# A change to a kernel

A Trainium2 kernel in Tile for eight cores. Each change is traced through the code before it is run; then its result is given, and at the end why.

## The inputs

From the reference program:

~~~python
D_MODEL = 1024
BATCH = 1
SEQ = 256
DEPTH = 1
D_MIX = D_MODEL
D_POOL = D_MIX // 2
POOL_WINDOWS = (2, 4, 8, 16)
N_POOL_GROUPS = len(POOL_WINDOWS)
POOL_GROUP = D_POOL // N_POOL_GROUPS
D_ATTN = D_MIX - D_POOL
HEAD_DIM = 64
N_HEADS = D_ATTN // HEAD_DIM
DILATED_PATTERNS = ((128, 1), (512, 4), (2048, 16))
Q_BLOCK = 128
N_EXPERTS = 32
TOP_K = 4
D_EXPERT = D_MODEL
SWIGLU_LIMIT = 7.0
SWIGLU_ALPHA = 1.702
EPS = 1e-5
NEG_INF = -1e30
kernel_name = 'hybrid_pool_dilated_attn_moe'
_drawn_inputs = setup_float32
def setup_float32(seed: int = 0) -> dict:
    key = jax.random.key(0)
    ks = jax.random.split(key, 14)
    f32 = jnp.float32
    d_in = D_POOL + 3 * D_ATTN
    nrm = lambda k, shape, scale: jax.random.normal(k, shape, f32) * scale
    return {
        'x': nrm(ks[0], (BATCH, SEQ, D_MODEL), 1.0),
        'g_mix': 1.0 + nrm(ks[1], (DEPTH, D_MODEL), 0.02),
        'w_in': nrm(ks[2], (DEPTH, D_MODEL, d_in), D_MODEL ** -0.5),
        'w_pool': nrm(ks[3], (DEPTH, N_POOL_GROUPS, POOL_GROUP, POOL_GROUP), POOL_GROUP ** -0.5),
        'pool_scale': 1.0 + nrm(ks[4], (DEPTH, D_POOL), 0.02),
        'w_out': nrm(ks[5], (DEPTH, D_MIX, D_MODEL), D_MIX ** -0.5),
        'g_ffn': 1.0 + nrm(ks[6], (DEPTH, D_MODEL), 0.02),
        'w_router': nrm(ks[7], (DEPTH, D_MODEL, N_EXPERTS), D_MODEL ** -0.5),
        'b_router': nrm(ks[8], (DEPTH, N_EXPERTS), 0.01),
        'w_gu': nrm(ks[9], (DEPTH, N_EXPERTS, D_MODEL, 2 * D_EXPERT), D_MODEL ** -0.5),
        'b_gu': nrm(ks[10], (DEPTH, N_EXPERTS, 2 * D_EXPERT), 0.01),
        'w_down': nrm(ks[11], (DEPTH, N_EXPERTS, D_EXPERT, D_MODEL), D_EXPERT ** -0.5),
        'b_down': nrm(ks[12], (DEPTH, N_EXPERTS, D_MODEL), 0.01),
        'g_final': 1.0 + nrm(ks[13], (D_MODEL,), 0.02),
    }
def setup_float32(seed=0):
    import zlib
    import numpy as np
    out = dict(_drawn_inputs(seed))
    spreads = {}
    factors = {'b_gu': 8.0, 'b_down': 8.0, 'g_final': 2.745}
    for name, (base, spread) in spreads.items():
        noise = np.random.default_rng([zlib.crc32(name.encode()), seed]).standard_normal(out[name].shape)
        drawn = base * np.exp(spread * noise) if base else spread * noise
        out[name] = __import__('jax').numpy.asarray(drawn.astype(out[name].dtype))
    for name, factor in factors.items():
        out[name] = (out[name] * factor).astype(out[name].dtype)
    return out
def setup_inputs():
    return {k: jnp.asarray(v).astype(jnp.bfloat16) for k, v in setup_float32(0).items()}
~~~

## The kernel

This version passes the check below.

~~~python
import numpy as np
import ml_dtypes
import concourse.bass as bass
import concourse.tile as tile
from concourse import mybir
BF = mybir.dt.bfloat16
F32 = mybir.dt.float32
ALU = mybir.AluOpType
ACTF = mybir.ActivationFunctionType
AX = mybir.AxisListType
I32 = mybir.dt.int32
EPS = 1e-5
C = 64
NB = 256 // C
NE = 4
PACE = 3
PACE_FROM, PACE_TO = 3, 22
HALF_FROM, HALF_TO = 0, 0
D = 1024
CA = 768
LAST_DOWN = ((0, 512, 0, 4), (0, 512, 4, 8), (512, CA, 0, 4), (512, CA, 4, 8), (CA, D, 0, 4), (CA, D, 4, 6), (CA, D, 6, 8))
AB = ("core_a", "core_b")
A8 = ("core_a", "core_b", "hbm")
GROUPS = [list(range(8))]
def input_shard_spec():
    return {
        "w_pool": (None, AB, "hbm", None),
        "pool_scale": (None, AB),
        "w_gu": (None, A8, None, None),
        "b_gu": (None, A8, None),
        "w_down": (None, A8, None, None),
        "b_down": (None, A8, None),
    }
def _bf(a):
    return np.ascontiguousarray(a.astype(ml_dtypes.bfloat16))
def _consts():
    p = np.arange(128)
    selx = np.zeros((128, 4, 2, 32))
    for j in range(4):
        for i in range(2):
            for pp in range(16):
                selx[(j // 2) * 16 + pp, j, i, i * 16 + pp] = 1
    band = np.zeros((8, 128, 384))
    for c in range(8):
        w = (2, 4, 8, 16)[c // 2]
        b = np.zeros((256, 256))
        for tt in range(256):
            s = max(tt + 1 - w, 0)
            b[s : tt + 1, tt] = 1.0 / (tt + 1 - s)
            b[tt, tt] -= 1.0
        band[c, :, 0:256] = b[0:128, :]
        band[c, :, 256:384] = b[128:256, 128:256]
    oh = np.zeros((32, 512 + 128 + 256))
    for j in range(8):
        oh[j, j * C : (j + 1) * C] = 1
    for q in range(4):
        oh[q, 512:640] = p // 16 % 4 == q
    oh[:, 640:] = selx.reshape(128, 256)[0:32]
    return _bf(band.reshape(1024, 384)), _bf(oh)
def kernel(tc, ins, outs):
    nc = tc.nc
    out = outs[0]
    band_np, oh_np = _consts()
    band_d = nc.inline_tensor(band_np, name="bandtab")
    oh_d = nc.inline_tensor(oh_np, name="ohtab")
    pid_sp = nc.sync.partition_id()
    pid_dve = nc.vector.partition_id()
    x = ins["x"][0]
    w_in = ins["w_in"][0]
    w_out = ins["w_out"][0]
    w_gu = ins["w_gu"][0]
    w_down = ins["w_down"][0]
    import contextlib
    with contextlib.ExitStack() as st:
        pool = lambda name, **k: st.enter_context(tc.tile_pool(name=name, **k))
        const = pool("const", bufs=1)
        wpool = pool("wts", bufs=1)
        x1h = const.tile([32, 2, D], BF, name="x1h")
        blk = const.tile([128, 128], F32, name="blk")
        hxf = const.tile([128, 2, D // 2 + 32], F32, name="hxf")
        hx = hxf[:].bitcast(BF)
        nhalf = const.tile([128, 2], F32, name="nhalf")
        ident = const.tile([128, 128], BF, name="ident")
        ones = const.tile([128, 128], BF, name="ones")
        upper = const.tile([128, 128], BF, name="upper")
        iota_t = const.tile([128, 256], F32, name="iota_t")
        s1 = contextlib.ExitStack()
        ph = s1.enter_context(tc.tile_pool(name="ph1", bufs=1))
        gv = ph.tile([17, 128], BF, name="gv")
        x_sb = ph.tile([128, 2, D], BF, name="x_sb")
        nc.sync.dma_start(out=x_sb[:, 0, :], in_=x[0:128, :])
        nc.scalar.dma_start(out=x_sb[:, 1, :], in_=x[128:256, :])
        w_in_sb = ph.tile([128, 8, 4, 64], BF, name="w_in_sb")
        wsrc = w_in.rearrange("(k p) (r c) -> p k r c", p=128, r=4)
        for r in (1, 2, 0, 3):
            nc.sync.dma_start(out=w_in_sb[:, :, r, :], in_=wsrc[:, :, r, bass.ds(pid_sp * 64, 64)])
        nc.scalar.dma_start(out=gv[0:8, :], in_=ins["g_mix"][0].rearrange("(k p) -> k p", p=128))
        nc.scalar.dma_start(out=gv[8:16, :], in_=ins["g_ffn"][0].rearrange("(k p) -> k p", p=128))
        nc.scalar.dma_start(out=gv[16:17, :], in_=ins["pool_scale"][:, :])
        wo_sb = ph.tile([128, 2, D], BF, name="wo_sb")
        band_grp = nc.sync.snap(pid_sp >> 1)
        nc.gpsimd.memset(ones[:], 1.0)
        nc.gpsimd.affine_select(out=ident[:], in_=ones[:], pattern=[[-1, 128]], compare_op=ALU.is_equal, fill=0.0, base=0, channel_multiplier=1)
        dist = ph.tile([128, 384], I32, name="dist")
        nc.gpsimd.iota(dist[:, 0:128], pattern=[[-1, 128]], base=0, channel_multiplier=1)
        nc.gpsimd.iota(dist[:, 128:384], pattern=[[-1, 256]], base=128, channel_multiplier=1)
        nc.gpsimd.memset(nhalf[:], -0.5)
        onesf = ph.tile([128, 128], F32, name="onesf")
        nc.gpsimd.memset(onesf[:], 1.0)
        cnt0 = ph.tile([128, 384], BF, name="cnt0")
        nc.vector.tensor_scalar(out=cnt0[:], in0=dist[:], scalar1=128.0, scalar2=None, op0=ALU.is_le)
        for m in (3, 15):
            dm = ph.tile([128, 384], I32, name=f"dm{m}")
            nc.vector.tensor_scalar(out=dm[:], in0=dist[:], scalar1=m, scalar2=None, op0=ALU.bitwise_and)
            cm = ph.tile([128, 384], BF, name=f"cm{m}")
            nc.vector.scalar_tensor_tensor(out=cm[:], in0=dm[:], scalar=0.0, in1=cnt0[:], op0=ALU.is_equal, op1=ALU.add)
            cnt0 = cm
        seen = ph.tile([128, 384], BF, name="seen")
        nc.vector.scalar_tensor_tensor(out=seen[:], in0=dist[:], scalar=0.0, in1=cnt0[:], op0=ALU.is_ge, op1=ALU.mult)
        mneg = ph.tile([128, 384], BF, name="mneg")
        nc.vector.tensor_scalar(out=mneg[:], in0=seen[:], scalar1=0.0, scalar2=-1e30, op0=ALU.is_equal, op1=ALU.mult)
        wchunks, wdmas = [0], []
        def wload(src, shape, name):
            t = wpool.tile(shape, BF, name=name, tag="w", bufs=28)
            parts = [(t[:], src)]
            wchunks[0] += 1
            if HALF_FROM <= wchunks[0] < HALF_TO:
                m = shape[1] // 2
                parts = [(t[:, 0:m], src[:, 0:m]), (t[:, m:], src[:, m:])]
            for o_, i_ in parts:
                d = nc.sync.dma_start(out=o_, in_=i_)
                n = len(wdmas)
                if PACE_FROM <= n < PACE_TO:
                    tc.add_manual_dep(
                        d.ins,
                        wdmas[n - PACE].ins.name,
                        mybir.DependencyInfo(mybir.DependencyClass.Sync, mybir.DependencyReason.DATA),
                        reason="keep the DMA queue short",
                    )
                wdmas.append(d)
            return t
        wgu_t, wd_t = [], []
        for e in range(NE):
            src = w_gu[e].rearrange("(k p) f -> p k f", p=128)
            ch = []
            for h in range(8):
                ch.append(wload(src[:, h, :], [128, 2 * D], f"wgu{e}_{h}"))
                if e == 0 and h == 1:
                    nc.sync.dma_start(out=wo_sb[:, 0, :], in_=w_out[bass.ds(band_grp * 128, 128), :])
                    nc.sync.dma_start(out=wo_sb[0:64, 1, :], in_=w_out[bass.ds(512 + pid_sp * 64, 64), :])
                    band = ph.tile([128, 384], BF, name="band")
                    nc.sync.dma_start(out=band[:], in_=band_d[bass.ds(pid_sp * 128, 128), :])
                    xm = ph.tile([32, D], BF, name="xm")
                    for a in range(2):
                        nc.sync.dma_start(out=xm[a * 16 : (a + 1) * 16, :], in_=x[bass.ds(a * 128 + pid_sp * 16, 16), :])
            wgu_t.append(ch)
            src = w_down[e].rearrange("(k p) f -> p k f", p=128)
            ch = []
            if e < NE - 1:
                for h in range(4):
                    ch.append(wload(src[:, 2 * h : 2 * h + 2, :], [128, 2, D], f"wd{e}_{h}"))
            else:
                for c0, c1_, k0, k1 in LAST_DOWN:
                    ch.append(wload(src[:, k0:k1, c0:c1_], [128, k1 - k0, c1_ - c0], f"wd{e}_{c0}_{k0}"))
            wd_t.append(ch)
        wp_sb = ph.tile([64, 128], BF, name="wp_sb")
        wr_sb = ph.tile([128, 8, 32], BF, name="wr_sb")
        gw = ph.tile([128, 8], BF, name="gw")
        br_sb = ph.tile([32, 32], BF, name="br_sb")
        bgu = const.tile([8, NE, 2, 128], BF, name="bgu")
        bdn = const.tile([NE, D], BF, name="bdn")
        oh = const.tile([32, 896], BF, name="oh")
        g4 = const.tile([4, 256], BF, name="g4")
        gfin = const.tile([128, 256], BF, name="gfin")
        def small_loads():
            nc.gpsimd.dma_start(out=wp_sb[:], in_=ins["w_pool"][0, 0])
            nc.gpsimd.dma_start(out=wr_sb[:], in_=ins["w_router"][0].rearrange("(p k) e -> p k e", k=8))
            nc.gpsimd.dma_start(out=gw[:], in_=ins["g_ffn"][0].rearrange("(p k) -> p k", k=8))
            nc.gpsimd.dma_start(out=br_sb[:], in_=ins["b_router"][0:1, :].to_broadcast([32, 32]))
            nc.gpsimd.dma_start(out=bgu[:], in_=ins["b_gu"][0].rearrange("e (g j f) -> j e g f", g=2, j=8))
            nc.gpsimd.dma_start(out=bdn[:], in_=ins["b_down"][0])
            nc.gpsimd.dma_start(out=oh[:], in_=oh_d[:, :])
            nc.gpsimd.dma_start(out=g4[:], in_=ins["g_final"][:].rearrange("(q c) -> q c", q=4))
            nc.gpsimd.affine_select(out=upper[:], in_=ones[:], pattern=[[1, 128]], compare_op=ALU.is_gt, fill=0.0, base=0, channel_multiplier=-1)
            nc.gpsimd.iota(iota_t[:], pattern=[[1, 256]], base=1, channel_multiplier=0, allow_small_or_imprecise_dtypes=True)
            d16 = ph.tile([128, 128], I32, name="d16")
            nc.gpsimd.iota(d16[:], pattern=[[-1, 128]], base=128, channel_multiplier=1)
            m16 = ph.tile([128, 128], I32, name="m16")
            nc.vector.tensor_scalar(out=m16[:], in0=d16[:], scalar1=15, scalar2=None, op0=ALU.bitwise_and)
            nc.gpsimd.memset(sel_t[:], 0.0)
            nc.gpsimd.memset(blk[:], 0.0)
            for o_ in (0, 48):
                nc.vector.tensor_scalar(out=sel_t[:, o_ : o_ + 16], in0=m16[:, 0:16], scalar1=0.0, scalar2=None, op0=ALU.is_equal)
            for o_ in (0, 64):
                nc.vector.tensor_scalar(out=blk[o_ : o_ + 64, o_ : o_ + 64], in0=m16[o_ : o_ + 64, o_ : o_ + 64], scalar1=0.0, scalar2=None, op0=ALU.is_equal)
        ident = ident[:]
        sel_t = const.tile([128, 64], BF, name="sel_t")
        sel = sel_t[:]
        selx = oh[:, 640:896].rearrange("p (j i c) -> p j i c", j=4, i=2)
        with s1:
            ps = s1.enter_context(tc.tile_pool(name="ps1", bufs=1, space=bass.MemoryType.PSUM))
            gv_ps = ps.tile([128, 32], BF, name="gv_ps", tag="pm")
            nc.tensor.transpose(gv_ps[:, 0:17], gv[:, :], ident[0:17, 0:17])
            gcol = const.tile([128, 17], F32, name="gcol")
            nc.vector.tensor_copy(out=gcol[:], in_=gv_ps[:, 0:17])
            ss = ph.tile([128, 2], F32, name="ss")
            junk0 = ph.tile([128, D], BF, name="junk0", tag="junk0")
            junk1 = ph.tile([128, D], BF, name="junk1", tag="junk1")
            nc.scalar.activation(out=junk0[:], in_=x_sb[:, 0, :], func=ACTF.Square, scale=1.0 / 32, accum_out=ss[:, 0:1])
            nc.vector.scalar_tensor_tensor(out=junk1[:], in0=x_sb[:, 1, :], scalar=1.0 / D, in1=x_sb[:, 1, :], op0=ALU.mult, op1=ALU.mult, accum_out=ss[:, 1:2])
            rstd = ph.tile([128, 2], F32, name="rstd")
            nc.vector.tensor_scalar(out=ss[:], in0=ss[:], scalar1=EPS, scalar2=None, op0=ALU.add)
            nc.gpsimd.tensor_tensor(out=rstd[:], in0=ss[:], in1=nhalf[:, 0:2], op=ALU.pow)
            xT = ph.tile([128, 8, 256], BF, name="xT")
            for kk in range(2):
                pt = ps.tile([128, 4, 256], BF, name=f"pt{kk}", tag=f"pt{kk}")
                for k4 in range(4):
                    k = kk * 4 + k4
                    for a in range(2):
                        nc.tensor.transpose(pt[:, k4, a * 128 : (a + 1) * 128], x_sb[:, a, k * 128 : (k + 1) * 128], ident)
                for k4 in range(4):
                    k = kk * 4 + k4
                    if k4 % 2 == 0:
                        nc.scalar.activation(out=xT[:, k, :], in_=pt[:, k4, :], func=ACTF.Copy, scale=gcol[:, k : k + 1])
                    else:
                        nc.vector.tensor_scalar(out=xT[:, k, :], in0=pt[:, k4, :], scalar1=gcol[:, k : k + 1], scalar2=None, op0=ALU.mult)
            dg = ph.tile([128, 2, 128], F32, name="dg")
            for a in range(2):
                nc.gpsimd.tensor_scalar(out=dg[:, a, :], in0=ident, scalar1=rstd[:, a : a + 1], scalar2=None, op0=ALU.mult)
            small_loads()
            wrg = ph.tile([128, 8, 32], F32, name="wrg")
            nc.gpsimd.tensor_tensor(out=wrg[:], in0=wr_sb[:], in1=gw[:].unsqueeze(2).to_broadcast([128, 8, 32]), op=ALU.mult)
            rb_ps = ps.tile([128, 256], F32, name="rb_ps", tag="pm2")
            nc.tensor.matmul(rb_ps[:], lhsT=onesf[:], rhs=dg[:].rearrange("p a t -> p (a t)"), start=True, stop=True)
            rb = ph.tile([128, 256], F32, name="rb")
            nc.scalar.copy(out=rb[:], in_=rb_ps[:])
            qk_ps = ps.tile([128, 256], F32, name="qk_ps", tag="qk")
            for k in range(8):
                nc.tensor.matmul(qk_ps[:], lhsT=w_in_sb[:, k, 1:3, :], rhs=xT[:, k, :], start=(k == 0), stop=(k == 7))
            uv_ps = ps.tile([128, 2, 128], F32, name="uv_ps", tag="uv")
            for a in range(2):
                for k in range(8):
                    nc.tensor.matmul(uv_ps[:, a, :].rearrange("p (r c) -> p r c", r=2), lhsT=xT[:, k, a * 128 : (a + 1) * 128], rhs=w_in_sb[:, k, 0:4:3, :], start=(k == 0), stop=(k == 7))
            qT = ph.tile([64, 256], BF, name="qT")
            kT = ph.tile([64, 256], BF, name="kT")
            nc.vector.scalar_tensor_tensor(out=qT[:], in0=qk_ps[0:64, :], scalar=0.125, in1=rb[0:64, :], op0=ALU.mult, op1=ALU.mult)
            nc.vector.tensor_tensor(out=kT[:], in0=qk_ps[64:128, :], in1=rb[64:128, :], op=ALU.mult)
            uv = ph.tile([128, 2, 128], BF, name="uv")
            for a in range(2):
                nc.scalar.activation(out=uv[:, a, :], in_=uv_ps[:, a, :], func=ACTF.Copy, scale=rstd[:, a : a + 1])
            s_ps = ps.tile([128, 384], F32, name="s_ps", tag="sps")
            nc.tensor.matmul(s_ps[:], lhsT=ident, rhs=mneg[:], start=True, stop=False)
            nc.tensor.matmul(s_ps[:, 0:128], lhsT=qT[:, 0:128], rhs=kT[:, 0:128], start=False, stop=False)
            nc.tensor.matmul(s_ps[:, 128:384], lhsT=qT[:, 128:256], rhs=kT[:, :], start=False, stop=True)
            nm = ph.tile([128, 2], F32, name="nm")
            l = ph.tile([128, 2], F32, name="l")
            p = ph.tile([128, 384], F32, name="p")
            pc = ph.tile([128, 384], F32, name="pc")
            pn = ph.tile([128, 384], BF, name="pn")
            rng = [(0, 128), (128, 384)]
            for a, (lo_, hi_) in enumerate(rng):
                nc.vector.tensor_reduce(out=nm[:, a : a + 1], in_=s_ps[:, lo_:hi_], axis=AX.X, op=ALU.max, negate=True)
                nc.scalar.activation(out=p[:, lo_:hi_], in_=s_ps[:, lo_:hi_], func=ACTF.Exp, bias=nm[:, a : a + 1], scale=1.0)
                nc.vector.scalar_tensor_tensor(out=pc[:, lo_:hi_], in0=p[:, lo_:hi_], scalar=1.0, in1=seen[:, lo_:hi_], op0=ALU.mult, op1=ALU.mult, accum_out=l[:, a : a + 1])
                nc.vector.reciprocal(out=l[:, a : a + 1], in_=l[:, a : a + 1])
                nc.vector.tensor_scalar(out=pn[:, lo_:hi_], in0=pc[:, lo_:hi_], scalar1=l[:, a : a + 1], scalar2=None, op0=ALU.mult)
            pT_ps = ps.tile([128, 384], BF, name="pT_ps", tag="pt0")
            for b in range(3):
                nc.tensor.transpose(pT_ps[:, b * 128 : (b + 1) * 128], pn[:, b * 128 : (b + 1) * 128], ident)
            pT = ph.tile([128, 384], BF, name="pT")
            nc.vector.tensor_copy(out=pT[:], in_=pT_ps[:])
            o_ps = ps.tile([64, 256], F32, name="o_ps", tag="pm")
            nc.tensor.matmul(o_ps[:], lhsT=uv[:, 0, 64:128], rhs=pT[:, 0:256], start=True, stop=False)
            nc.tensor.matmul(o_ps[:, 128:256], lhsT=uv[:, 1, 64:128], rhs=pT[:, 256:384], start=False, stop=True)
            oT = ph.tile([64, 256], BF, name="oT")
            nc.vector.tensor_copy(out=oT[:], in_=o_ps[:])
            pl_ps = ps.tile([64, 256], F32, name="pl_ps", tag="pm2")
            nc.tensor.matmul(pl_ps[:], lhsT=uv[:, 0, 0:64], rhs=band[:, 0:256], start=True, stop=False)
            nc.tensor.matmul(pl_ps[:, 128:256], lhsT=uv[:, 1, 0:64], rhs=band[:, 256:384], start=False, stop=True)
            plT = ph.tile([64, 256], BF, name="plT")
            nc.scalar.copy(out=plT[:], in_=pl_ps[:])
            yp_ps = ps.tile([128, 256], F32, name="yp_ps", tag="pm2")
            nc.tensor.matmul(yp_ps[:], lhsT=wp_sb[:], rhs=plT[:], start=True, stop=True)
            ypT = ph.tile([128, 256], BF, name="ypT")
            nc.scalar.activation(out=ypT[:], in_=yp_ps[:], func=ACTF.Copy, scale=gcol[:, 16:17])
            xmT_ps = ps.tile([128, 8, 32], BF, name="xmT_ps", tag="pm")
            for k in range(8):
                nc.tensor.transpose(xmT_ps[:, k, :], xm[:].rearrange("t (p k) -> t k p", k=8)[:, k, :], ident[0:32, 0:32])
            xmT = ph.tile([128, 8, 32], F32, name="xmT")
            nc.vector.tensor_copy(out=xmT[:], in_=xmT_ps[:])
            part = ph.tile([128, 2, D], BF, name="part")
            tags = ["qk", "uv", "sps", "pt1"]
            for a in range(2):
                for h in range(2):
                    pp = ps.tile([128, 512], F32, name=f"pp{a}{h}", tag=tags[a * 2 + h])
                    nc.tensor.matmul(pp[:], lhsT=ypT[:, a * 128 : (a + 1) * 128], rhs=wo_sb[:, 0, h * 512 : (h + 1) * 512], start=True, stop=False)
                    nc.tensor.matmul(pp[:], lhsT=oT[:, a * 128 : (a + 1) * 128], rhs=wo_sb[0:64, 1, h * 512 : (h + 1) * 512], start=False, stop=True)
                    if h == 0:
                        nc.vector.tensor_copy(out=part[:, a, h * 512 : (h + 1) * 512], in_=pp[:])
                    else:
                        nc.scalar.copy(out=part[:, a, h * 512 : (h + 1) * 512], in_=pp[:])
            recv = ph.tile([128, 2, D], BF, name="recv")
            with tc.collective(replica_groups=GROUPS, shared_outs=[recv[:]], sems=1) as cc:
                (sm,) = cc.sems
                inc = cc.remote_dma_broadcast_einops(recv[:], part[:], remote_sem=sm, rearrange="R (S p) a c -> S (R p) a c")
                cc.wait_inc(sm, inc, acquire=[recv[:]])
            x1_ps = [ps.tile([32, 512], F32, name=f"x1_ps{h}", tag=("qk", "uv")[h]) for h in range(2)]
            x1T_ps = ps.tile([128, 8, 32], F32, name="x1T_ps", tag="pm")
            for k in range(8):
                for a in range(2):
                    nc.tensor.matmul(x1T_ps[:, k, :], lhsT=recv[:, a, :].rearrange("t (p k) -> t k p", k=8)[:, k, :], rhs=sel[:, a * 32 : (a + 1) * 32], start=(a == 0), stop=(a == 1))
            x1T = ph.tile([128, 8, 32], F32, name="x1T")
            nc.vector.tensor_tensor(out=x1T[:], in0=x1T_ps[:], in1=xmT[:], op=ALU.add)
            sq = ph.tile([128, 8, 32], F32, name="sq")
            nc.scalar.activation(out=sq[:], in_=x1T[:], func=ACTF.Square, scale=1.0 / 32)
            lg_ps = ps.tile([32, 64], F32, name="lg_ps", tag="pm2")
            for k in range(8):
                nc.tensor.matmul(lg_ps[:, 0:32], lhsT=x1T[:, k, :], rhs=wrg[:, k, :], start=(k == 0), stop=(k == 7))
            for k in range(8):
                nc.tensor.matmul(lg_ps[:, 32:33], lhsT=sq[:, k, :], rhs=onesf[:, 0:1], start=(k == 0), stop=(k == 7))
            for h in range(2):
                hs = slice(h * 512, (h + 1) * 512)
                nc.tensor.matmul(x1_ps[h][:], lhsT=ident[0:32, 0:32], rhs=xm[:, hs], start=True, stop=False)
                for a in range(2):
                    nc.tensor.matmul(x1_ps[h][:], lhsT=sel[:, a * 32 : (a + 1) * 32], rhs=recv[:, a, hs], start=False, stop=(a == 1))
            r2 = ph.tile([32, 1], F32, name="r2")
            nc.vector.tensor_scalar(out=r2[:], in0=lg_ps[:, 32:33], scalar1=EPS, scalar2=None, op0=ALU.add)
            nc.gpsimd.tensor_tensor(out=r2[:], in0=r2[:], in1=nhalf[0:32, 0:1], op=ALU.pow)
            hrowf = ph.tile([32, D // 2 + 32], F32, name="hrowf")
            hrow = hrowf[:].bitcast(BF)
            nc.scalar.activation(out=hrow[:, 0:512], in_=x1_ps[0][:], func=ACTF.Copy, scale=r2[:, 0:1])
            lg = ph.tile([32, 32], F32, name="lg")
            nc.vector.scalar_tensor_tensor(out=lg[:], in0=lg_ps[:, 0:32], scalar=r2[:, 0:1], in1=br_sb[:], op0=ALU.mult, op1=ALU.add)
            m8 = ph.tile([32, 8], F32, name="m8")
            nc.vector.max(out=m8[:], in_=lg[:])
            nm2 = ph.tile([32, 1], F32, name="nm2")
            nc.vector.tensor_scalar(out=nm2[:], in0=m8[:, 0:1], scalar1=-1.0, scalar2=None, op0=ALU.mult)
            eg = ph.tile([32, 32], F32, name="eg")
            nc.scalar.activation(out=eg[:], in_=lg[:], func=ACTF.Exp, bias=nm2[:, 0:1], scale=1.0)
            nc.scalar.activation(out=hrow[:, 512:1024], in_=x1_ps[1][:], func=ACTF.Copy, scale=r2[:, 0:1])
            em = ph.tile([32, 32], F32, name="em")
            sm4 = ph.tile([32, 1], F32, name="sm4")
            nc.vector.scalar_tensor_tensor(out=em[:], in0=lg[:], scalar=m8[:, 3:4], in1=eg[:], op0=ALU.is_ge, op1=ALU.mult, accum_out=sm4[:])
            nc.vector.reciprocal(out=sm4[:], in_=sm4[:])
            rowi = nc.vector.tensor_scalar(out=hrowf[:, D // 2 :], in0=em[:], scalar1=sm4[:, 0:1], scalar2=None, op0=ALU.mult)
            for h in range(2):
                hs = slice(h * 512, (h + 1) * 512)
                xi = nc.vector.tensor_copy(out=x1h[:, 0, hs], in_=x1_ps[h][:])
                tc.add_manual_dep(xi.ins, rowi.ins.name, mybir.DependencyInfo(mybir.DependencyClass.Sync, mybir.DependencyReason.DATA), reason="after the row that is sent")
                nc.vector.tensor_tensor(out=x1h[:, 1, hs], in0=x1_ps[h][:], in1=x1h[:, 0, hs], op=ALU.subtract)
            with tc.collective(replica_groups=GROUPS, shared_outs=[hxf[:]], sems=1) as cc:
                (sm,) = cc.sems
                inc = cc.remote_dma_broadcast_einops(hxf[:], hrowf[:], remote_sem=sm, repeat="R (a p) c -> S (R p) a c", sizes={"a": 2})
                cc.wait_inc(sm, inc, acquire=[hxf[:]])
        mo = pool("moe", bufs=1)
        pm = pool("pmoe", bufs=1, space=bass.MemoryType.PSUM)
        cmb = mo.tile([128, 2, NE], F32, name="cmb")
        nc.vector.tensor_copy(out=cmb[:], in_=hxf[:, :, bass.ds(D // 2 + pid_dve * NE, NE)])
        msk = mo.tile([128, 2, NE], BF, name="msk")
        nc.vector.tensor_scalar(out=msk[:], in0=cmb[:], scalar1=0.0, scalar2=None, op0=ALU.is_gt)
        pos_ps = pm.tile([128, 2, NE], F32, name="pos_ps", tag="G")
        nc.tensor.matmul(pos_ps[:], lhsT=upper[:], rhs=msk[:], start=True, stop=False)
        nc.tensor.matmul(pos_ps[:, 1, :], lhsT=ones[:], rhs=msk[:, 0, :], start=False, stop=True)
        posm = mo.tile([128, 2, NE], F32, name="posm")
        nc.vector.scalar_tensor_tensor(out=posm[:], in0=pos_ps[:], scalar=1.0, in1=msk[:], op0=ALU.add, op1=ALU.mult)
        P = mo.tile([128, 2, NE, C], BF, name="P")
        for a in range(2):
            for e in range(NE):
                nc.vector.tensor_scalar(out=P[:, a, e, :], in0=iota_t[:, 0:C], scalar1=posm[:, a, e : e + 1], scalar2=None, op0=ALU.is_equal)
        cnt_ps = pm.tile([128, NE], F32, name="cnt_ps", tag="L")
        for a in range(2):
            nc.tensor.matmul(cnt_ps[:], lhsT=ones[:], rhs=msk[:, a, :], start=(a == 0), stop=(a == 1))
        cnt_i = const.tile([1, NE], I32, name="cnt_i")
        nc.vector.tensor_scalar(out=cnt_i[:], in0=cnt_ps[0:1, :], scalar1=float(C), scalar2=1.0, op0=ALU.min, op1=ALU.max)
        cnt_r = const.tile([1, NE], I32, name="cnt_r")
        nc.vector.tensor_copy(out=cnt_r[:], in_=cnt_ps[0:1, :])
        cnt_m = const.tile([1, 1], I32, name="cnt_m")
        nc.vector.tensor_reduce(out=cnt_m[:], in_=cnt_ps[0:1, :], axis=AX.X, op=ALU.max)
        cmb16 = mo.tile([128, 2, NE], BF, name="cmb16")
        nc.vector.tensor_copy(out=cmb16[:], in_=cmb[:])
        hg = [mo.tile([128, 2, NE, C], BF, name=f"hg{kk}") for kk in range(4)]
        for kk in range(4):
            gp = pm.tile([128, 2, NE * C], F32, name=f"gp{kk}", tag=f"acc{kk}")
            for k2 in range(2):
                k = kk * 2 + k2
                for a in range(2):
                    nc.tensor.matmul(gp[:, k2, :], lhsT=hx[:, a, k * 128 : (k + 1) * 128], rhs=P[:, a, :, :].rearrange("p e c -> p (e c)"), start=(a == 0), stop=(a == 1))
            for k2 in range(2):
                k = kk * 2 + k2
                o_ = hg[kk][:, k2, :, :].rearrange("p e c -> p (e c)")
                if kk % 2 == 0:
                    nc.scalar.activation(out=o_, in_=gp[:, k2, :], func=ACTF.Copy, scale=gcol[:, 8 + k : 9 + k])
                else:
                    nc.vector.tensor_scalar(out=o_, in0=gp[:, k2, :], scalar1=gcol[:, 8 + k : 9 + k], scalar2=None, op0=ALU.mult)
        shp = {}
        def shape_for(e):
            v = nc.values_load(cnt_i[0:1, e : e + 1], engines=(mybir.EngineType.PE,), min_val=1, max_val=C, skip_runtime_bounds_check_because="clamped to 1..C when written")
            sr = nc.tensor.shape_register(e)
            nc.tensor.move_shape([sr], [[(1, v)]])
            shp[e] = sr
        PgT = [mo.tile([128, 2, 128], BF, name=f"PgT{e}") for e in range(NE)]
        cT = mo.tile([NE, 2, 128], BF, name="cT")
        acc = {(a, h): pm.tile([128, 512], F32, name=f"acc{a}{h}", tag=f"acc{2 * a + h}") for a in range(2) for h in range(2)}
        def scatter_prep():
            pg = mo.tile([128, 2, NE, 2, C], BF, name="pg")
            for e in range(NE):
                tp = pm.tile([128, 2, 128], BF, name=f"tp{e}", tag=f"Y{e % 2}")
                for a in range(2):
                    nc.vector.tensor_scalar(out=pg[:, a, e, :, :], in0=P[:, a, e, :].unsqueeze(1).to_broadcast([128, 2, C]), scalar1=cmb[:, a, e : e + 1], scalar2=1.0 / 1.702, op0=ALU.mult, op1=ALU.mult)
                    nc.tensor.transpose(tp[:, a, :], pg[:, a, e, :, :].rearrange("p d c -> p (d c)"), ident)
                nc.vector.tensor_copy(out=PgT[e][:], in_=tp[:])
            gf_ps = pm.tile([128, 256], F32, name="gf_ps", tag="Y1")
            nc.tensor.matmul(gf_ps[:], lhsT=oh[0:4, 512:640], rhs=g4[:], start=True, stop=True)
            nc.vector.tensor_copy(out=gfin[:], in_=gf_ps[:])
        def scatter_bias():
            ct_ps = pm.tile([NE, 2, 128], BF, name="ct_ps", tag="Y0")
            for a in range(2):
                nc.tensor.transpose(ct_ps[:, a, :], cmb16[:, a, :], ident)
            nc.vector.tensor_copy(out=cT[:], in_=ct_ps[:])
            for a in range(2):
                for h in range(2):
                    nc.tensor.matmul(acc[a, h][:], lhsT=cT[:, a, :], rhs=bdn[:, h * 512 : (h + 1) * 512], start=False, stop=False)
        def gate_up(nm, bias, rhs, wts, sh):
            G = pm.tile([128, 8 * C], F32, name=f"G{nm}", tag="G")
            L = pm.tile([128, 8 * C], F32, name=f"L{nm}", tag="L")
            for g, t in enumerate((G, L)):
                nc.tensor.matmul(t[:], lhsT=bias[:, g, :], rhs=oh[0:8, 0:512], start=True, stop=False)
            for k in range(8):
                w = wts(k)
                for g, t in enumerate((G, L)):
                    for j in range(8):
                        f0 = (g * 8 + j) * 128
                        o_, r_ = t[:, j * C : (j + 1) * C], rhs(k)
                        if sh is not None:
                            o_, r_ = o_.shape_from_register(sh), r_.shape_from_register(sh)
                        nc.tensor.matmul(o_, lhsT=w[:, f0 : f0 + 128], rhs=r_, start=False, stop=(k == 7 and j == 7))
            act = mo.tile([128, 8, C], BF, name=f"act{nm}", tag="act", bufs=2)
            gc = mo.tile([128, 512], F32, name=f"gc{nm}", tag="gc", bufs=2)
            gs = mo.tile([128, 512], F32, name=f"gs{nm}", tag="gs", bufs=2)
            lc = mo.tile([128, 512], F32, name=f"lc{nm}", tag="lc", bufs=2)
            nc.vector.tensor_scalar(out=gc[:], in0=G[:], scalar1=7.0, scalar2=None, op0=ALU.min)
            nc.scalar.activation(out=gs[:], in_=gc[:], func=ACTF.Silu, scale=1.702)
            if nm == f"{NE - 1}":
                nc.scalar.activation(out=epst[:, 1:2], in_=gs[:, 0:1], func=ACTF.Square)
                nc.scalar.activation(out=epst[:, 1:2], in_=epst[:, 1:2], func=ACTF.Sqrt)
            nc.vector.tensor_scalar(out=lc[:], in0=L[:], scalar1=7.0, scalar2=-7.0, op0=ALU.min, op1=ALU.max)
            nc.vector.scalar_tensor_tensor(out=act[:].rearrange("p j c -> p (j c)"), in0=lc[:], scalar=1.0, in1=gs[:], op0=ALU.add, op1=ALU.mult)
            return act
        def scatter(e, h, cs, ysb, last):
            for a in range(2):
                nc.tensor.matmul(acc[a, h][:, cs], lhsT=PgT[e][:, a, :], rhs=ysb[:, cs], start=(e == 0), stop=last)
        def down(e):
            Y = [pm.tile([128, 512], F32, name=f"Y{e}{h}", tag=f"Y{h}") for h in range(2)]
            ysb = [mo.tile([128, 512], BF, name=f"ysb{e}{h}", tag=f"ysb{h}", bufs=2) for h in range(2)]
            for kk in range(4):
                for h in range(2):
                    for k2 in range(2):
                        nc.tensor.matmul(Y[h][k2 * 64 : k2 * 64 + 64, :], lhsT=acts[e][:, 2 * kk + k2, :], rhs=wd_t[e][kk][:, k2, h * 512 : (h + 1) * 512], start=(kk == 0), stop=(kk == 3))
            nc.scalar.copy(out=ysb[0][:], in_=Y[0][:])
            nc.vector.tensor_copy(out=ysb[1][:], in_=Y[1][:])
            for h in range(2):
                scatter(e, h, slice(0, 512), ysb[h], False)
        epst = mo.tile([128, 2], F32, name="epst")
        nc.vector.memset(epst[:], EPS)
        acts = {}
        for e in range(NE - 1):
            shape_for(e)
            acts[e] = gate_up(f"{e}", bgu[:, e, :, :], lambda k: hg[k // 2][:, k % 2, e, :], lambda k: wgu_t[e][k], shp[e])
            if e == 0:
                scatter_prep()
            down(e)
        scatter_bias()
        fb = pool("fb", bufs=1)
        vm = nc.values_load(cnt_m[0:1, 0:1], min_val=0, max_val=256)
        def overflow(e, b):
            nm = f"f{b}"
            Pf = fb.tile([128, 2, C], BF, name=f"P{nm}", tag="Pf")
            pgf = fb.tile([128, 2, C], BF, name=f"pg{nm}", tag="pgf")
            for a in range(2):
                nc.vector.tensor_scalar(out=Pf[:, a, :], in0=iota_t[:, b * C : (b + 1) * C], scalar1=pof[:, a : a + 1], scalar2=None, op0=ALU.is_equal)
                nc.vector.tensor_scalar(out=pgf[:, a, :], in0=Pf[:, a, :], scalar1=cof[:, a : a + 1], scalar2=1.0 / 1.702, op0=ALU.mult, op1=ALU.mult)
            gpf = pm.tile([128, 8, C], F32, name=f"gp{nm}", tag="Y0")
            for k in range(8):
                for a in range(2):
                    nc.tensor.matmul(gpf[:, k, :], lhsT=hx[:, a, k * 128 : (k + 1) * 128], rhs=Pf[:, a, :], start=(a == 0), stop=(a == 1))
            hgf = fb.tile([128, 8, C], BF, name=f"hg{nm}", tag="hgf")
            nc.vector.tensor_tensor(out=hgf[:], in0=gpf[:], in1=gcol[:, 8:16].unsqueeze(2).to_broadcast([128, 8, C]), op=ALU.mult)
            tpf = pm.tile([C, 2, 128], BF, name=f"tp{nm}", tag="Y1")
            for a in range(2):
                nc.tensor.transpose(tpf[:, a, :], pgf[:, a, :], ident)
            PgTf = fb.tile([C, 2, 128], BF, name=f"PgT{nm}", tag="PgTf")
            nc.vector.tensor_copy(out=PgTf[:], in_=tpf[:])
            def wf(src, k):
                t = fb.tile([128, 2 * D], BF, name=f"w{nm}_{k}", tag="wf", bufs=3)
                nc.sync.dma_start(out=t[:].rearrange("p (q c) -> p q c", q=src.shape[1]), in_=src)
                return t
            gsrc = w_gu[bass.ds(e, 1)].rearrange("e (k p) f -> p (e k) f", p=128)
            dsrc = w_down[bass.ds(e, 1)].rearrange("e (k p) f -> p (e k) f", p=128)
            act = gate_up(nm, bof, lambda k: hgf[:, k, :], lambda k: wf(gsrc[:, k : k + 1, :], k), None)
            Y = [pm.tile([C, 512], F32, name=f"Y{nm}{h}", tag=f"Y{h}") for h in range(2)]
            for kk in range(4):
                w = wf(dsrc[:, 2 * kk : 2 * kk + 2, :], 8 + kk)
                for k2 in range(2):
                    k = 2 * kk + k2
                    for h in range(2):
                        nc.tensor.matmul(Y[h][:], lhsT=act[:, k, :], rhs=w[:, k2 * D + h * 512 : k2 * D + (h + 1) * 512], start=(k == 0), stop=(k == 7))
            yf = fb.tile([C, D], BF, name=f"y{nm}", tag="yf")
            for h in range(2):
                nc.vector.tensor_copy(out=yf[:, h * 512 : (h + 1) * 512], in_=Y[h][:])
                for a in range(2):
                    nc.tensor.matmul(acc[a, h][:], lhsT=PgTf[:, a, :], rhs=yf[:, h * 512 : (h + 1) * 512], start=False, stop=False)
        with tc.If(vm > C, preferred_fallthrough_block=False):
            with tc.For_i(0, NE) as ev:
                ve = nc.values_load(cnt_r[0:1, bass.ds(ev, 1)], min_val=0, max_val=256)
                pof = fb.tile([128, 2], F32, name="pof", tag="pof")
                nc.vector.tensor_copy(out=pof[:].unsqueeze(2), in_=posm[:, :, bass.ds(ev, 1)])
                cof = fb.tile([128, 2], F32, name="cof", tag="cof")
                nc.vector.tensor_copy(out=cof[:].unsqueeze(2), in_=cmb[:, :, bass.ds(ev, 1)])
                bof = fb.tile([8, 2, 128], BF, name="bof", tag="bof")
                nc.vector.tensor_copy(out=bof[:].unsqueeze(1), in_=bgu[:, bass.ds(ev, 1), :, :])
                for b in range(1, NB):
                    with tc.If(ve > b * C):
                        overflow(ev, b)
        e = NE - 1
        shape_for(e)
        act = gate_up(f"{e}", bgu[:, e, :, :], lambda k: hg[k // 2][:, k % 2, e, :], lambda k: wgu_t[e][k], shp[e])
        cols = ((0, 512), (512, CA), (CA, D))
        p2 = [mo.tile([128, 2, c1_ - c0], BF, name=f"p2{i}") for i, (c0, c1_) in enumerate(cols)]
        recv2 = [mo.tile([128, 2, c1_ - c0], BF, name=f"recv2{i}") for i, (c0, c1_) in enumerate(cols)]
        wl = wd_t[e]
        wk = (
            lambda k: wl[k // 4][:, k % 4, :],
            lambda k: wl[2 + k // 4][:, k % 4, :],
            lambda k: wl[4][:, k, :] if k < 4 else wl[5 + (k - 4) // 2][:, k % 2, :],
        )
        yl = [mo.tile([128, c1_ - c0], BF, name=f"yl{i}") for i, (c0, c1_) in enumerate(cols)]
        chain = [None]
        def seq(mm):
            if chain[0] is not None:
                tc.add_manual_dep(mm.ins, chain[0].ins.name, mybir.DependencyInfo(mybir.DependencyClass.Sync, mybir.DependencyReason.DATA), reason="order of arrival")
            chain[0] = mm
        def y_part(i, ks):
            for k in ks:
                r0 = k % 2 * 64
                seq(nc.tensor.matmul(Yl[i][r0 : r0 + 64, :], lhsT=act[:, k, :], rhs=wk[i](k), start=(k < 2), stop=(k > 5)))
        def a_part(i):
            c0, c1_ = cols[i]
            h0 = c0 // 512 * 512
            for a in range(2):
                seq(nc.tensor.matmul(acc[a, c0 // 512][:, c0 - h0 : c1_ - h0], lhsT=PgT[e][:, a, :], rhs=yl[i][:], start=False, stop=True, skip_group_check=(i == 2)))
            nc.scalar.copy(out=p2[i][:, 0, :], in_=acc[0, c0 // 512][:, c0 - h0 : c1_ - h0])
            nc.vector.tensor_copy(out=p2[i][:, 1, :], in_=acc[1, c0 // 512][:, c0 - h0 : c1_ - h0])
        warm = pm.tile([128, 512], F32, name="warm", tag="Y1")
        for _ in range(4):
            nc.tensor.matmul(warm[:], lhsT=ident, rhs=wgu_t[e][7][:, 0:512], start=True, stop=True)
        Yl = [pm.tile([128, c1_ - c0], F32, name=f"Y3{i}", tag=("Y0", "Y1", "G")[i]) for i, (c0, c1_) in enumerate(cols)]
        y_part(0, range(8))
        nc.scalar.copy(out=yl[0][:], in_=Yl[0][:])
        y_part(1, range(0, 4))
        a_part(0)
        y_part(1, range(4, 8))
        nc.vector.tensor_copy(out=yl[1][:], in_=Yl[1][:])
        y_part(2, range(0, 8))
        nc.scalar.copy(out=yl[2][:], in_=Yl[2][:])
        a_part(1)
        a_part(2)
        with tc.collective(replica_groups=GROUPS, shared_outs=[t[:] for t in recv2], sems=3) as cc:
            incs = []
            for h in range(3):
                incs.append(cc.remote_dma_broadcast_einops(recv2[h][:], p2[h][:], remote_sem=cc.sems[h], rearrange="R (S p) a c -> S (R p) a c"))
            for h in range(3):
                cc.wait_inc(cc.sems[h], incs[h], acquire=[recv2[h][:]])
        x2_ps = pm.tile([128, 256], F32, name="x2_ps", tag="L")
        for j in range(4):
            nc.tensor.matmul(x2_ps[32 * j : 32 * j + 32, :], lhsT=selx[0:32, j, 0, :], rhs=x1h[:, 0, (j % 2) * 512 : (j % 2) * 512 + 256], start=True, stop=False, skip_group_check=True)
            nc.tensor.matmul(x2_ps[32 * j : 32 * j + 32, :], lhsT=selx[0:32, j, 1, :], rhs=x1h[:, 0, (j % 2) * 512 + 256 : (j % 2) * 512 + 512], start=False, stop=False, skip_group_check=True)
            nc.tensor.matmul(x2_ps[32 * j : 32 * j + 32, :], lhsT=selx[0:32, j, 0, :], rhs=x1h[:, 1, (j % 2) * 512 : (j % 2) * 512 + 256], start=False, stop=False, skip_group_check=True)
            nc.tensor.matmul(x2_ps[32 * j : 32 * j + 32, :], lhsT=selx[0:32, j, 1, :], rhs=x1h[:, 1, (j % 2) * 512 + 256 : (j % 2) * 512 + 512], start=False, stop=False, skip_group_check=True)
        for q in range(4):
            src, c0 = (recv2[0], q * 256) if q < 2 else (recv2[q - 1], 0)
            for a in range(2):
                j = 2 * a + q // 2
                nc.tensor.matmul(x2_ps[32 * j : 32 * j + 32, :], lhsT=sel[:, q % 2 * 32 : q % 2 * 32 + 32], rhs=src[:, a, c0 : c0 + 256], start=False, stop=(q % 2 == 1), skip_group_check=True)
        jf = mo.tile([128, 256], BF, name="jf")
        s3 = mo.tile([128, 1], F32, name="s3")
        nc.scalar.activation(out=jf[:], in_=x2_ps[:], func=ACTF.Square, scale=1.0 / 32, accum_out=s3[:])
        ss_ps = pm.tile([128, 1], F32, name="ss_ps", tag="Y0")
        nc.tensor.matmul(ss_ps[:], lhsT=blk[:], rhs=s3[:], start=True, stop=True)
        rs3 = mo.tile([128, 1], F32, name="rs3")
        nc.scalar.activation(out=rs3[:], in_=ss_ps[:], func=ACTF.Sqrt, bias=epst[:, 0:1], scale=1.0)
        nc.vector.reciprocal(out=rs3[:], in_=rs3[:])
        x2g = mo.tile([128, 256], F32, name="x2g")
        nc.vector.tensor_tensor(out=x2g[:], in0=x2_ps[:], in1=gfin[:], op=ALU.mult)
        orow = mo.tile([128, 256], BF, name="orow")
        nc.vector.tensor_scalar(out=orow[:], in0=x2g[:], scalar1=rs3[:, 0:1], scalar2=None, op0=ALU.mult)
        oj = [mo.tile([128, 512], BF, name=f"oj{j}") for j in range(4)]
        with tc.collective(replica_groups=GROUPS, shared_outs=[t[:] for t in oj], sems=4) as cc:
            for j in range(4):
                inc = cc.remote_dma_broadcast_einops(oj[j][:], orow[32 * j : 32 * j + 32, :], remote_sem=cc.sems[j], repeat="R (n p) c -> S (R p) (n c)", sizes={"n": 2})
            for j in range(4):
                cc.wait_inc(cc.sems[j], inc, acquire=[oj[j][:]])
                nc.sync.dma_start(out=out[0, j // 2 * 128 : j // 2 * 128 + 128, j % 2 * 512 : j % 2 * 512 + 512], in_=oj[j][:])
~~~

## The check

Each version is built for the chip and then run in the instruction-level simulator with its race detector on. The run must end, and the outputs must be finite and agree with the reference within bounds. A version can fail by a data race, a semaphore race, a deadlock, NaN or inf, wrong values, a read of memory that it has not written, or a refusal by the build. The simulator fills memory that was never written with NaN and refuses most reads of bytes that still belong to an earlier tile. Tile gives a tile its slot at its first write; tiles of one tag take their slots in the order in which the code first writes them, while other ready work may be reordered; a deadlock over slots is found when the kernel is built. The race detector takes semaphore waits and drains, with what follows from them, as order. Queue order serves between TensorE's matmuls and transposes, except in the row-tile case below; on another engine it does not order a compute instruction's write after an earlier compute instruction's read, whatever the distance. It also counts as data races, when nothing orders them, two engines on one PSUM bank and 32-partition quadrant, reads included; two matmuls from different row tiles of one tiling mode into one bank and quadrant; and two Pool instructions in which different Q7 cores both read or both write the same 16 partitions, the cores being counted from each operand's start partition. A wait on an engine's compute instruction covers its earlier compute instructions. Most reads of SBUF or PSUM bytes last written under another tensor's name are refused, padding included.

## Change 1, to the kernel above

~~~diff
--- before.py
+++ after.py
@@ -434,7 +434,7 @@
                         if sh is not None:
                             o_, r_ = o_.shape_from_register(sh), r_.shape_from_register(sh)
                         nc.tensor.matmul(o_, lhsT=w[:, f0 : f0 + 128], rhs=r_, start=False, stop=(k == 7 and j == 7))
-            act = mo.tile([128, 8, C], BF, name=f"act{nm}", tag="act", bufs=2)
+            act = mo.tile([128, 8, C], BF, name=f"act{nm}", tag="act" if sh is not None else "actf", bufs=2)
             gc = mo.tile([128, 512], F32, name=f"gc{nm}", tag="gc", bufs=2)
             gs = mo.tile([128, 512], F32, name=f"gs{nm}", tag="gs", bufs=2)
             lc = mo.tile([128, 512], F32, name=f"lc{nm}", tag="lc", bufs=2)
@@ -468,8 +468,8 @@
             acts[e] = gate_up(f"{e}", bgu[:, e, :, :], lambda k: hg[k // 2][:, k % 2, e, :], lambda k: wgu_t[e][k], shp[e])
             if e == 0:
                 scatter_prep()
-            down(e)
-        scatter_bias()
+            if e < NE - 2:
+                down(e)
         fb = pool("fb", bufs=1)
         vm = nc.values_load(cnt_m[0:1, 0:1], min_val=0, max_val=256)
         def overflow(e, b):
@@ -521,6 +521,8 @@
                 for b in range(1, NB):
                     with tc.If(ve > b * C):
                         overflow(ev, b)
+        down(NE - 2)
+        scatter_bias()
         e = NE - 1
         shape_for(e)
         act = gate_up(f"{e}", bgu[:, e, :, :], lambda k: hg[k // 2][:, k % 2, e, :], lambda k: wgu_t[e][k], shp[e])
@@ -560,9 +562,10 @@
         a_part(0)
         y_part(1, range(4, 8))
         nc.vector.tensor_copy(out=yl[1][:], in_=Yl[1][:])
-        y_part(2, range(0, 8))
+        y_part(2, range(0, 4))
+        a_part(1)
+        y_part(2, range(4, 8))
         nc.scalar.copy(out=yl[2][:], in_=Yl[2][:])
-        a_part(1)
         a_part(2)
         with tc.collective(replica_groups=GROUPS, shared_outs=[t[:] for t in recv2], sems=3) as cc:
             incs = []
~~~

### Trace

1. The diff, in order.
 - `gate_up`: the `act` tile takes tag `"act"` if `sh` is set, otherwise a new tag `"actf"`, `bufs=2`, pool `mo`.
 - Expert loop: `down(e)` runs only for `e < NE - 2`, so e = 0, 1. `scatter_bias()` leaves this place.
 - After the `If`/`For_i` block: `down(2)`, then `scatter_bias()`, ahead of `shape_for(3)`. This touches tags Y0, Y1, `ysb0`, `ysb1` and the acc banks.
 - Tail: `y_part(2, ...)` is split 0–3 and 4–7 with `a_part(1)` between, and the `yl[2]` copy follows `a_part(1)`. This touches bank G, the acc h = 1 banks and the `chain` edges.

2. Which calls get `"actf"`? Experts 0–3 pass `shp[e]`; only `overflow` passes `None`. Tag `act` therefore runs: act0 slot 0, act1 slot 1, act2 slot 0 (act0 is last read by `down(0)`, traced before), act3 slot 1 (act1 released by `down(1)`). act2 lives across the block while the overflow tiles rotate in their own two slots, so no loop tile needs act2's slot.

3. Space: `[128, 8, 64]` bf16 is 1024 bytes per partition, and two slots add 2048. Const is about 18016, weights 28 × 4096 = 114688, `mo` about 46850 with the new tag, `fb` about 17000. The sum is near 196550 bytes; the Trainium skill's SBUF page gives about 208 KiB (212992) usable, which leaves some 16 KiB.

4. Can the weight stream starve with `down(2)` later? Chunks number 12 per expert for 0–2 (0–11, 12–23, 24–35), then 8 + 7 = 15 for expert 3 (36–50), over 28 slots. Chunk 28 needs one earlier chunk released; chunk 50 needs 23 of them, and chunks 0–23, up to `wd1_3`, are all read ahead of the block. The moved `down(2)` releases chunks 32–35, which no later chunk needs. The sync queue's weight loads, and the `wf` loads in the block, wait on nothing behind the block.

5. PSUM tags across the block. Before it: Y20/Y21 used to be written there; now the last Y users are Y10/Y11 with their copies. In the block: `gpf` Y0, `tpf` Y1, `G`, `L`, then Y0/Y1. After it: Y20 Y0, Y21 Y1, `ct_ps` Y0, `warm` Y1, Y30 Y0, Y31 Y1, Y32 G. Each is first written in code order, and each earlier tile has all its readers traced earlier (`ysb` copies, `cT` copy). No slot cycle appears.

6. Does moving expert 2's scatter behind overflow break accumulation? `start=(e == 0)` clears acc only at expert 0, and `down(0)` stays in front. Overflow, expert 2 and the bias all use `start=False`, over banks whose columns expert 0 wrote entirely. Addition order changes only by fp32 rounding. `scatter_bias` has K = 4, with its row tile at 0; the other writers of acc have K = 128, or K = 64 from row 0, so no two row tiles of one mode meet.

7. Moved reads: `down(2)` reads `acts[2]`, `wd_t[2]`, `PgT[2]`; `scatter_bias` reads `cmb16`, `bdn`. All are written before the block under those names, and the block writes none of them. `acts[e]` uses the parameter, so a late call picks expert 2. If no count exceeds 64, the block is skipped and these reads are unaffected.

8. Tail chain: y1(0–3), a0, y1(4–7), y2(0–3), a1, y2(4–7), a2. Does a1 wait on anything after itself? It needs `yl[1]`, copied on Vector from Y31, whose last matmul is k = 7, earlier in the chain. Scalar then has the `p2[1]` copy (needs a1) before the `yl[2]` copy (needs y2 k = 7); both producers lie earlier in the PE order. No cycle forms.

9. Bank clashes there: while Scalar and Vector read acc[0,1] and acc[1,1] columns 0–255, PE writes bank G for y2(4–7), a separate bank. a2 then writes columns 256–511 of the same acc banks; Tile's bank tracker orders it after the copies on the same tensor, as those copies are traced first. Y32's group stays open across a1, but its zero region is bank G, and a1 starts no group. k = 0, 1 start the two halves; 6, 7 stop them.

10. Forecast: no fault found. The riskiest new access is act2 read by `down(2)` after a block that allocates activations; `tag="act" if sh is not None else "actf"` closes it. Residual doubt is the builder's handling of a tag first used inside the conditional, though `fb`'s tags are likewise first written there. The version should pass.

Verdict before the run: it passes the check (chance of passing: 90 in 100).

### Result

The version passed the check.

## Why change 1 passed

A near version deadlocked:

~~~text
concourse.bass_interp.DeadlockException: Deadlock detected!
Tile actf1_1346 (needed by I-1134, BassTileConditionalBlock from kernel.py::512) is waiting for a slot of tag 'act' of pool 'moe' (bufs=2); only 1 of that tag's slots is held (by act2_1109), but this control-flow block can't start until as many are free as its body uses.
If the tiles on a line above must be live at the same time, raise bufs= for their tag or give some of them another tag.
Core 0, ins I-1831, InstMatmult from kernel.py::458 deadlocked waiting for instruction I-1798, InstMatmult from kernel.py::506 to start in instruction I-1831
[cut]
~~~

From that version to this one:

~~~diff
--- before.py
+++ after.py
@@ -435,5 +435,5 @@
                             o_, r_ = o_.shape_from_register(sh), r_.shape_from_register(sh)
                         nc.tensor.matmul(o_, lhsT=w[:, f0 : f0 + 128], rhs=r_, start=False, stop=(k == 7 and j == 7))
-            act = mo.tile([128, 8, C], BF, name=f"act{nm}", tag="act", bufs=2)
+            act = mo.tile([128, 8, C], BF, name=f"act{nm}", tag="act" if sh is not None else "actf", bufs=2)
             gc = mo.tile([128, 512], F32, name=f"gc{nm}", tag="gc", bufs=2)
             gs = mo.tile([128, 512], F32, name=f"gs{nm}", tag="gs", bufs=2)
~~~

The change carries `act2` across the `If` block, because `down(NE - 2)`, which reads `acts[2]`, now comes after it. `overflow` calls `gate_up` inside that block with `sh` equal to `None`, and `gate_up` allocates an activation tile. The place most likely to break was the tag of that tile.

In the near version it was `tag="act"` with `bufs=2`. The message says `actf1` waits for a slot of tag `act`, that "only 1 of that tag's slots is held (by act2_1109)", and that the block "can't start until as many are free as its body uses". `act2` is released only by the matmuls of `down(NE - 2)`, and by the message's last line such a matmul (line 458) waits for one inside the block (line 506) to start, so the two wait on each other. One free slot was not enough.

The rule comes from the message: for the tiles that its body allocates, a control-flow block needs as many slots of their tag free as the body uses before it starts. The line `tag="act" if sh is not None else "actf"` takes the overflow tiles off tag `act`, so `act2` holds nothing the block needs. In the kernel before the change `down(e)` ran for e = 2 before the block, which released `act2` first.

Tile found the near version's deadlock while building, so nothing of it reaches a chip.

The trace in hindsight. The forecast was right. Step 2 decided it: overflow alone uses `actf`, "so no loop tile needs act2's slot". It did not state the message's rule that a block waits for all its slots at entry; the separate tag satisfies that rule as well.

Incomplete, though not false, in step 5: "Each is first written in code order, and each earlier tile has all its readers traced earlier (`ysb` copies, `cT` copy)". `warm` on Y1 has no reader; its slot is released after its own matmuls.

Step 3's sum rests on approximate pool totals. Step 10's doubt about a tag first used inside the conditional is settled for the build and simulator: the version passed.

To carry over. When a change keeps a tile that the body does not use live across a Tile `If` or loop block, check that its tag still has as many free slots as the block's body uses for the tiles it allocates, and otherwise raise `bufs=` or give the body's tiles another tag, since the block cannot start until those slots are free.
